# A change to a kernel

A Trainium2 kernel in Tile. Each change is traced through the code before it is run; then its result is given, and at the end why.

## The inputs

From the reference program:

~~~python
D_MODEL = 1024
BATCH = 1
SEQ = 2048
DEPTH = 1
GRID_W = 64
N_HEADS = 8
N_KV_HEADS = 2
HEAD_DIM = 64
GQA_GROUP = N_HEADS // N_KV_HEADS
ATTN_WIDTH = N_HEADS * HEAD_DIM
KV_WIDTH = N_KV_HEADS * HEAD_DIM
LRU_WIDTH = D_MODEL - ATTN_WIDTH
LRU_BLOCKS = 8
LRU_BLOCK = LRU_WIDTH // LRU_BLOCKS
LRU_C = 8.0
LRU_CONV_W = 4
D_FF = 3 * D_MODEL
FFN_CONV_W = 3
Q_BLOCK = 128
ROPE_THETA = 10000.0
EPS = 1e-6
IN_WIDTH = ATTN_WIDTH + 2 * KV_WIDTH + 2 * LRU_WIDTH
kernel_name = "hymba_attn_rglru_convffn_encoder"
_drawn_inputs = setup_inputs
def setup_inputs(seed: int = 0) -> dict:
    key = jax.random.key(seed)
    ks = jax.random.split(key, 32)
    f32 = jnp.float32
    def nrm(k, shape, scale):
        return jax.random.normal(k, shape, f32) * scale
    def gain(k, shape):
        return 1.0 + 0.02 * jax.random.normal(k, shape, f32)
    def lam_init(k):
        u = jax.random.uniform(k, (DEPTH, LRU_WIDTH), f32, 0.9, 0.999)
        a = u ** (1.0 / LRU_C)
        return jnp.log(a) - jnp.log1p(-a)
    L = DEPTH
    return {
        "x": jax.random.normal(ks[0], (BATCH, SEQ, D_MODEL), f32),
        "norm1_g": gain(ks[1], (L, D_MODEL)),
        "w_in": nrm(ks[2], (L, D_MODEL, IN_WIDTH), D_MODEL ** -0.5),
        "q_norm_g": gain(ks[3], (L, HEAD_DIM)),
        "k_norm_g": gain(ks[4], (L, HEAD_DIM)),
        "lru_conv_w": nrm(ks[5], (L, LRU_CONV_W, LRU_WIDTH), LRU_CONV_W ** -0.5),
        "lru_conv_b": nrm(ks[6], (L, LRU_WIDTH), 0.01),
        "wa_f": nrm(ks[7], (L, LRU_BLOCKS, LRU_BLOCK, LRU_BLOCK), LRU_BLOCK ** -0.5),
        "ba_f": nrm(ks[8], (L, LRU_BLOCKS, LRU_BLOCK), 0.01),
        "wx_f": nrm(ks[9], (L, LRU_BLOCKS, LRU_BLOCK, LRU_BLOCK), LRU_BLOCK ** -0.5),
        "bx_f": nrm(ks[10], (L, LRU_BLOCKS, LRU_BLOCK), 0.01),
        "lam_f": lam_init(ks[11]),
        "wa_b": nrm(ks[12], (L, LRU_BLOCKS, LRU_BLOCK, LRU_BLOCK), LRU_BLOCK ** -0.5),
        "ba_b": nrm(ks[13], (L, LRU_BLOCKS, LRU_BLOCK), 0.01),
        "wx_b": nrm(ks[14], (L, LRU_BLOCKS, LRU_BLOCK, LRU_BLOCK), LRU_BLOCK ** -0.5),
        "bx_b": nrm(ks[15], (L, LRU_BLOCKS, LRU_BLOCK), 0.01),
        "lam_b": lam_init(ks[16]),
        "w_out": nrm(ks[17], (L, D_MODEL, D_MODEL), D_MODEL ** -0.5),
        "norm2_g": gain(ks[18], (L, D_MODEL)),
        "w_up": nrm(ks[19], (L, D_MODEL, 2 * D_FF), D_MODEL ** -0.5),
        "up_conv_w": nrm(ks[20], (L, FFN_CONV_W, 2 * D_FF), FFN_CONV_W ** -0.5),
        "up_conv_b": nrm(ks[21], (L, 2 * D_FF), 0.01),
        "w_down": nrm(ks[22], (L, D_FF, D_MODEL), D_FF ** -0.5),
        "final_g": gain(ks[23], (D_MODEL,)),
    }
def setup_inputs(seed=0):
    import zlib
    import numpy as np
    out = dict(_drawn_inputs(seed))
    spreads = {}
    factors = {'norm1_g': 4.126,
     'q_norm_g': 8.0,
     'k_norm_g': 8.0,
     'ba_f': 43.027,
     'bx_f': 40.27,
     'ba_b': 47.772,
     'bx_b': 43.629,
     'norm2_g': 11.763,
     'up_conv_b': 22.38,
     'final_g': 8.447}
    for name, (base, spread) in spreads.items():
        noise = np.random.default_rng([zlib.crc32(name.encode()), seed]).standard_normal(out[name].shape)
        drawn = base * np.exp(spread * noise) if base else spread * noise
        out[name] = __import__('jax').numpy.asarray(drawn.astype(out[name].dtype))
    for name, factor in factors.items():
        out[name] = (out[name] * factor).astype(out[name].dtype)
    return out
~~~

## The kernel

This version passes the check below. Parts that the changes do not touch are left out, as marked.

~~~python
import math
from contextlib import ExitStack
import numpy as np
import concourse.bass as bass
import concourse.tile as tile
from concourse import mybir
from concourse._compat import with_exitstack
F32 = mybir.dt.float32
F32R = mybir.dt.float32r
BF16 = mybir.dt.bfloat16
I32 = mybir.dt.int32
AF = mybir.ActivationFunctionType
ALU = mybir.AluOpType
AX = mybir.AxisListType
PSUM = bass.MemoryType.PSUM
DRAM = bass.MemoryType.DRAM
S = 2048
D = 1024
KT = 8
NB = 4
# ... lines 21 to 23 left out
CT = 4
FT = 24
# ... lines 26 to 32 left out
def advance(g, n):
    for _ in range(n):
        next(g, None)
def tail_part(g, n):
    for _ in range(n):
        next(g, None)
        yield
def chain(*gens):
    for g in gens:
        yield from g
def run_all(*streams):
    live = [[g, 0, n] for g, n in streams if g is not None]
    while live:
        live.sort(key=lambda s: (s[1] + 1) / s[2])
        s = live[0]
        try:
            next(s[0])
            s[1] += 1
        except StopIteration:
            live.remove(s)
@with_exitstack
def block_kernel(ctx, tc, x, g1, wqkv, wxy, qkg, rope, cw, cb, wg, bg, lam, w_out, g2,
                 w_up, ucw, ucb, w_down, gf, ident, out):
    nc = tc.nc
    ACT, DVE, POOL, PE, SP = nc.scalar, nc.vector, nc.gpsimd, nc.tensor, nc.sync
    def dma(out, in_):
        SP.dma_start(out=raw_bits(out), in_=raw_bits(in_))
    const = ctx.enter_context(tc.tile_pool(name="const", bufs=1))
    dram = ctx.enter_context(tc.tile_pool(name="dram", bufs=1, space=DRAM))
    def load_const(name, shape, src):
        t = const.tile(shape, F32, name=name)
        dma(out=t, in_=src)
        return t
    qhi_d = [dram.tile([H * HD, 512], F32R, name=f"qhi_d{c}") for c in range(NB)]
    qlo_d = [dram.tile([H * HD, 512], F32R, name=f"qlo_d{c}") for c in range(NB)]
    khi_d = [dram.tile([128, 512], F32R, name=f"khi_d{c}") for c in range(NB)]
    klo_d = [dram.tile([128, 512], F32R, name=f"klo_d{c}") for c in range(NB)]
    v_d = [dram.tile([128, 4, KV, 128], F32R, name=f"v_d{c}") for c in range(NB)]
    lru_d = [dram.tile([128, 4, S], F32, name=f"lru_d{ct}") for ct in range(CT)]
    o_d = [dram.tile([4, 128, 512], F32, name=f"o_d{c}") for c in range(NB)]
    sig_d = dram.tile([NB * 4, 2, 512], F32, name="sig_d")
    rin_d = dram.tile([NB * 4, 2, 512], F32, name="rin_d")
    x1_d = [dram.tile([4, 128, D], F32, name=f"x1_d{c}") for c in range(NB)]
    h2_d = [dram.tile([128, 2, D], F32R, name=f"h2_d{k}") for k in range(KT)]
    def rsqrt(pool, ss, n, scale, tag):
        v = pool.tile([128, n], F32, tag=f"{tag}v", name=f"{tag}v")
        y = pool.tile([128, n], F32, tag=f"{tag}y", name=f"{tag}y")
        t = pool.tile([128, n], F32, tag=f"{tag}t", name=f"{tag}t")
# ... lines 81 to 87 stand in the diff
        return y
    def split(hi, lo, src, e_hi, e_lo):
        if e_hi is ACT:
            ACT.activation(out=hi, in_=src, func=AF.Copy)
        elif e_hi is POOL:
            POOL.tensor_scalar(hi, src, 1.0, 1.0, ALU.mult, ALU.mult)
# ... lines 94 to 106 stand in the diff
            yield
    with tc.manual_schedule():
        idn = load_const("idn", [128, 128], ident)
        g1_s = load_const("g1_s", [128, KT], g1)
        g2_s = load_const("g2_s", [128, KT], g2)
        rstd1 = const.tile([128, 16], F32, name="rstd1")
        edge = const.tile([128, 2 * KT], F32R, name="edge")
        def opener(stack, side="left"):
            def pool(name, bufs, **kw):
                return stack.enter_context(tc.tile_pool(name=name, bufs=bufs, side=side, **kw))
            return pool
        ph1 = ExitStack()
        pool = opener(ph1)
        hp = pool("hp", 9)
        xp = pool("xp", 4)
        ps_t = pool("ps_t", 2, space=PSUM)
        ps_g = pool("ps_g", 2, space=PSUM)
        phr = ExitStack()
        pool = opener(phr, "right")
        lw = pool("l_w", 1)
# ... lines 127 to 132 stand in the diff
            for r in range(4):
# ... lines 134 to 140 stand in the diff
                    for r in (r0, r0 + 1):
                        junk = t2p.tile([128, D], BF16, tag="gy", name="junk")
                        ACT.activation(out=junk, in_=xt[b][r], func=AF.Square, accum_out=ss[:, r - r0:r - r0 + 1])
                        yield
# ... lines 145 to 160 stand in the diff
        bg_s = lw.tile([128, 4, CT], F32, name="bg_s")
        cw_s = lw.tile([128, CT, 4], F32, name="cw_s")
        cb_s = lw.tile([128, CT], F32, name="cb_s")
        lam_s = lw.tile([128, 2 * CT], F32, name="lam_s")
        w8 = lw.tile([128, 2 * CT], F32, name="w8")
        w8n = lw.tile([128, 2 * CT], F32, name="w8n")
        st = lw.tile([128, CT], F32, name="st")
        def decay():
            a1 = t1.tile([128, 2 * CT], F32, name="la")
            y = t1.tile([128, 2 * CT], F32, name="ly")
            z = t1.tile([128, 2 * CT], F32, name="lz")
            q = t1.tile([128, 2 * CT], F32, name="lq")
            DVE.tensor_scalar(a1, lam_s, -1.0, None, ALU.mult)
            DVE.tensor_tensor(out=a1, in0=a1, in1=lam_s, op=ALU.min)
            ACT.activation(out=y, in_=a1, func=AF.Exp)
            DVE.tensor_scalar(z, y, 2.0, None, ALU.add)
            DVE.reciprocal(out=z, in_=z)
            DVE.tensor_tensor(out=z, in0=z, in1=y, op=ALU.mult)
            DVE.tensor_tensor(out=q, in0=z, in1=z, op=ALU.mult)
            DVE.tensor_scalar(y, q, 1.0 / 17, 1.0 / 15, ALU.mult, ALU.add)
            for c in (13, 11, 9, 7, 5, 3, 1):
                DVE.tensor_tensor(out=y, in0=y, in1=q, op=ALU.mult)
                DVE.tensor_scalar(y, y, 1.0 / c, None, ALU.add)
            DVE.tensor_tensor(out=y, in0=y, in1=z, op=ALU.mult)
            DVE.tensor_scalar(a1, lam_s, -1.0, 0.0, ALU.mult, ALU.max)
            DVE.scalar_tensor_tensor(out=y, in0=y, scalar=2.0, in1=a1, op0=ALU.mult, op1=ALU.add)
            DVE.tensor_scalar(w8, y, 8.0, None, ALU.mult)
            DVE.tensor_scalar(w8n, y, -8.0, None, ALU.mult)
        xr = {}
        def lru(s, e, b):
            n = e - s
            o = s - 512 * b + 4
            for c0 in range(0, CT, 2):
                rt, it, xcs = {}, {}, {}
                for ct in (c0, c0 + 1):
                    xc = t1.tile([128, 512], F32, tag=f"xc{ct % 2}", name="xc")
                    xcs[ct] = xc
                    src = lambda j: xr[b, ct][:, o + j - 2:o + j - 2 + n]
                    POOL.tensor_scalar(xc[:, 0:n], src(0), cw_s[:, ct, 0:1], cb_s[:, ct:ct + 1], ALU.mult, ALU.add)
                    for j in range(1, 4):
                        DVE.scalar_tensor_tensor(out=xc[:, 0:n], in0=src(j), scalar=cw_s[:, ct, j:j + 1],
                                                 in1=xc[:, 0:n], op0=ALU.mult, op1=ALU.add)
                    yield
                for _ in range(6):
                    yield
                for ct in (c0, c0 + 1):
                    for g in range(4):
                        ps = ps_g.tile([128, 512], F32, tag="pg", name="pg")
                        PE.matmul(ps[:, 0:n], lhsT=wg_s[:, g, ct, :], rhs=xcs[ct][:, 0:n], start=True, stop=True)
                        d = t1.tile([128, 512], F32, tag=f"g{g}{ct % 2}", name="gate")
                        ACT.activation(out=d[:, 0:n], in_=ps[:, 0:n], func=AF.Sigmoid, bias=bg_s[:, g, ct:ct + 1])
                        (rt if g % 2 == 0 else it)[ct, g // 2] = d
                        if g % 2:
# ... lines 214 to 327 stand in the diff
            phz = ExitStack()
            ps_q = pool("a_pq", 2, space=PSUM)
            ps_k = pool("a_pk", 2, space=PSUM)
# ... lines 331 to 343 stand in the diff
                tab = s1.tile([128, 2, 2, 4, HD], F32, tag="tab", name="tab")
                for i in range(2):
                    gcos = qkg_s[:, i:i + 1, :].to_broadcast([128, 4, HD])
                    POOL.tensor_tensor(out=tab[:, i, 0], in0=cs[:, 0], in1=gcos, op=ALU.mult)
                    for o in range(2):
                        gs = qkg_s[:, i:i + 1, 32 * (1 - o):32 * (1 - o) + 32].to_broadcast([128, 4, 32])
                        POOL.tensor_tensor(out=tab[:, i, 1, :, 32 * o:32 * o + 32],
                                           in0=cs[:, 1, :, 32 * o:32 * o + 32], in1=gs, op=ALU.mult)
                return tab
            def rope_rows(z, y, tab, i, nh):
                DVE.tensor_tensor(out=z, in0=z, in1=y.to_broadcast([128, nh, HD]), op=ALU.mult)
                t2 = sp_.tile([128, nh, HD], F32, tag="sq", name="t2")
# ... lines 356 to 358 left out
                POOL.tensor_tensor(out=t2.rearrange("p h (o d) -> p h o d", o=2), in0=zs,
                                   in1=sin.to_broadcast([128, nh, 2, 32]), op=ALU.mult)
                DVE.tensor_tensor(out=z, in0=z, in1=cos.to_broadcast([128, nh, HD]), op=ALU.mult)
                DVE.tensor_tensor(out=z, in0=z, in1=t2, op=ALU.add)
            zq_t, zk_t = {}, {}
            def kv_proj(b):
                zk_t[b] = s1.tile([128, 4, 128], F32, tag="zk", name="zk_s")
                ssk = sp_.tile([128, 8], F32, tag="ssk", name="ssk")
                vhl = s1.tile([128, 4, KV, 128], F32R, tag="vhl", name="vhl")
                for r in range(4):
                    rows = slice(r * 128, (r + 1) * 128)
                    ps = ps_k.tile([128, 256], F32, tag="zk", name="zk")
# ... lines 371 to 378 stand in the diff
                    DVE.tensor_reduce(out=ssk[:, r * 2:r * 2 + 2],
                                      in_=sq[:, 0:128].rearrange("p (h d) -> p h d", d=HD), axis=AX.X, op=ALU.add)
                    ACT.activation(out=zk_t[b][:, r, :], in_=ps[:, 0:128], func=AF.Copy)
                    vps = ps[:, 128:256].rearrange("p (g d) -> p g d", d=HD)
                    ACT.activation(out=vhl[:, r, :, 64:128], in_=vps, func=AF.Copy)
                    DVE.tensor_tensor(out=vhl[:, r, :, 0:64], in0=vps, in1=f32(vhl[:, r, :, 64:128]), op=ALU.subtract)
                    yield
                dma(out=v_d[b], in_=vhl)
                zk_t[b, "y"] = rsqrt(sp_, ssk, 8, 1.0 / HD, "r8")
            def to_dram(zs, hi_d, lo_d):
                tp = ps_t.tile([128, 512], F32, tag="tp", name="tz")
                for r in range(4):
                    PE.transpose(tp[:, r * 128:(r + 1) * 128], zs[r], idn)
                th = sp_.tile([128, 512], F32R, tag="th", name="th")
                tl = sp_.tile([128, 512], F32R, tag="tl", name="tl")
                split(th, tl, tp, ACT, DVE)
                dma(out=hi_d, in_=th)
                dma(out=lo_d, in_=tl)
            def k_post(b, tab):
                y = zk_t[b, "y"].rearrange("p (r h o) -> p r h o", r=4, o=1)
                for r in range(4):
                    z = zk_t[b][:, r, :].rearrange("p (h d) -> p h d", d=HD)
                    rope_rows(z, y[:, r], (tab[:, 1, 0, r, :], tab[:, 1, 1, r, :]), 1, 2)
                    yield
                to_dram([zk_t[b][:, r, :] for r in range(4)], khi_d[b], klo_d[b])
                yield
            def q_proj(b):
                ssq = sp_.tile([128, 32], F32, tag="ssq", name="ssq")
                zq_t[b] = []
                for r in range(4):
                    rows = slice(r * 128, (r + 1) * 128)
                    ps = ps_q.tile([128, 512], F32, tag="zq", name="zq")
# ... lines 411 to 418 stand in the diff
                    sq = sp_.tile([128, 512], F32, tag="sq", name="sq")
                    ACT.activation(out=sq, in_=ps, func=AF.Square)
                    DVE.tensor_reduce(out=ssq[:, r * 8:r * 8 + 8], in_=sq.rearrange("p (h d) -> p h d", d=HD),
                                      axis=AX.X, op=ALU.add)
                    z = zps[b % 2 if len(zps) > 1 else 0].tile([128, 512], F32, tag="zq", name="zq_s")
                    ACT.activation(out=z, in_=ps, func=AF.Copy)
                    zq_t[b].append(z)
                    yield
                zq_t[b, "y"] = rsqrt(sp_, ssq, 32, 1.0 / HD, "r32")
            def q_post(b, tab):
                y = zq_t[b, "y"].rearrange("p (r h o) -> p r h o", r=4, o=1)
                for r in range(4):
                    z = zq_t[b][r].rearrange("p (h d) -> p h d", d=HD)
                    rope_rows(z, y[:, r], (tab[:, 0, 0, r, :], tab[:, 0, 1, r, :]), 0, 8)
                    yield
                for p in range(4):
                    to_dram([zq_t[b][r][:, p * 128:(p + 1) * 128] for r in range(4)],
                            qhi_d[b][p * 128:(p + 1) * 128, :], qlo_d[b][p * 128:(p + 1) * 128, :])
                    yield
            tabs = {}
            def load_kv(b):
                cols = slice(b * 512, (b + 1) * 512)
                for g in range(KV):
                    dma(out=ka[g][0:64, cols], in_=khi_d[b][g * 64:(g + 1) * 64, :])
# ... lines 443 to 452 stand in the diff
            zps.append(opener(phz, "right")("a_z2", 4))
            ka = [kvp.tile([128, S], F32R, name=f"ka{g}") for g in range(KV)]
            kb = [kvp.tile([65, S], F32R, name=f"kb{g}") for g in range(KV)]
            vt = kvp.tile([128, 16, KV, 130], F32R, name="vt")
# ... lines 457 to 477 stand in the diff
        wop = pool("d_w", 1)
        lp = pool("d_l", 2)
        mlp = pool("d_ml", 2)
        mp = pool("d_m", 2)
        wo_hi = wop.tile([128, KT, D], F32R, name="wo_hi")
        wo_lo = wop.tile([128, KT, D], F32R, name="wo_lo")
        stb = wop.tile([128, CT], F32, name="stb")
        def split_wo():
            for k in range(KT):
                raw = lp.tile([128, D], F32, tag="l", name="raw")
                dma(out=raw, in_=w_out[:, k, :])
                for j in range(4):
                    cols = slice(j * 256, j * 256 + 256)
                    split(wo_hi[:, k, cols], wo_lo[:, k, cols], raw[:, cols], POOL, POOL)
                    yield
        mix = {}
        def mix_lru(v):
            cols = slice(v * 256, (v + 1) * 256)
            def load(ct):
                t = lp.tile([128, 4, 256], F32, tag="l", name="l")
                dma(out=t, in_=lru_d[ct][:, :, cols])
# ... lines 499 to 501 left out
            for ct in range(CT):
                a, bq, hf, gy = (ld[ct][:, i, :] for i in range(4))
                hb = lp.tile([128, 256], F32, tag="hb", name="hb")
                DVE.tensor_tensor_scan(out=hb[:, ::-1], data0=a[:, ::-1], data1=bq[:, ::-1],
                                       initial=0.0 if v == 2 * NB - 1 else stb[:, ct:ct + 1],
# ... lines 507 to 511 left out
                lo = mlp.tile([128, 256], F32R, tag=f"ml{ct}", name="ml")
# ... lines 513 to 517 left out
        def mix_att(v):
# ... lines 519 to 522 left out
            for p in range(4):
                o = o4[:, p, :]
                hi = mp.tile([128, 256], F32R, tag=f"mh{p}", name="mh")
                lo = mp.tile([128, 256], F32R, tag=f"ml{p}", name="ml")
# ... lines 527 to 529 left out
        with ExitStack() as ph:
# ... lines 531 to 537 left out
            ps_mx = pool("c_pmx", 1, space=PSUM)
            ps_s = pool("c_ps", 3, space=PSUM)
# ... lines 540 to 557 left out
            for i in range(2):
                POOL.memset(zz[i], 0.0)
            POOL.memset(ones, 0.0)
            POOL.memset(ones[:, 64:65], 1.0)
            POOL.memset(f32(ones_r), 0.0)
            POOL.memset(f32(ones_r[:, 64:65]), 1.0)
# ... lines 564 to 567 left out
            def max_step(s):
                u, i = divmod(s, 16)
                if u >= NU:
                    return
                qt, kc = divmod(i, 4)
# ... lines 573 to 579 stand in the diff
                if i == 15:
                    DVE.tensor_reduce(out=zz[u % 2][:, :, 64:65], in_=mxt.pop(u), axis=AX.X, op=ALU.max, negate=True)
            def max_row(u):
                if u >= NU:
                    return
                pb[u] = ps = ps_b.tile([65, 512], F32, tag="b", name="b")
                for qt in range(4):
                    PE.transpose(ps[0:65, qt * 128:(qt + 1) * 128], zz[u % 2][:, qt, :], idn)
                ACT.activation(out=qb[u][64:65, :], in_=ps[64:65, :], func=AF.Copy)
            sps, probs, acc, pa, pb, pair = {}, {}, {}, {}, {}, {}
            def score(s):
# ... lines 591 to 595 left out
                ps = ps_s.tile([128, 512], F32, tag="s", name="s")
                PE.matmul(ps, lhsT=ka[g][:, keys], rhs=qa[u], start=True, stop=False)
                PE.matmul(ps, lhsT=kb[g][:, keys], rhs=qb[u], start=False, stop=True)
                sps[s] = ps
            def prob(s):
                if s >= 16 * NU:
                    return
                ps = sps.pop(s)
# ... lines 604 to 626 left out
            def finish(u):
# ... lines 628 to 635 left out
                rows = slice(half * 64, half * 64 + 64)
# ... lines 637 to 702 left out
        with ExitStack() as ph:
# ... lines 704 to 707 left out
            ps_t = pool("d_pt", 2, space=PSUM)
            ps_m = pool("d_pm", 3, space=PSUM)
            h2 = {1: [h2p.tile([128, 2, HALO], F32R, tag=f"h{k}", name="h2") for k in range(KT)]}
            NV = 2 * NB
            xt, x1t = {}, {}
            def load_x(n):
                if n >= 0:
                    xt[n] = xp.tile([128, D], F32, tag="x", name="x_t")
                    dma(out=xt[n], in_=x[n * 128:(n + 1) * 128, :])
            def emit_out(v):
                ss = sp_.tile([128, 2], F32, tag="ss", name="ss")
                x1t[v] = []
                for r in range(2):
                    n0 = 2 * v + 1 - r
                    rows = slice((1 - r) * 128, (2 - r) * 128)
                    ps = [ps_m.tile([128, 512], F32, tag="po", name="po") for _ in range(2)]
                    x1 = xt.pop(n0)
                    for i in range(2):
                        n = 0
                        for k in (4, 5, 6, 7, 0, 1, 2, 3):
                            hi, lo = mix[v, k]
# ... lines 729 to 744 left out
            def emit_h2(v):
                src = x1t.pop(v)
                for k0 in range(0, KT, 2):
                    tp = ps_t.tile([128, 2, 256], F32, tag="tp", name="tp")
# ... lines 749 to 752 left out
                    if v < 4:
                        st_ = hs.tile([128, 2, 2, 256], F32R, tag="st", name="st")
                    for j in range(2):
                        k = k0 + j
                        if v >= 4:
                            hi, lo = (h2[1][k][:, e, 1 + (v - 4) * 256:257 + (v - 4) * 256] for e in range(2))
                        else:
                            hi, lo = st_[:, j, 0, :], st_[:, j, 1, :]
                        ACT.activation(out=hi, in_=tp[:, j], func=AF.Copy, scale=g2_s[:, k:k + 1])
                        DVE.scalar_tensor_tensor(out=lo, in0=tp[:, j], scalar=g2_s[:, k:k + 1], in1=f32(hi),
                                                 op0=ALU.mult, op1=ALU.subtract)
                        for e, t in enumerate((hi, lo)):
                            if v == 4:
                                POOL.tensor_scalar(edge[:, 2 * k + e:2 * k + e + 1], f32(t[:, 0:1]), 1.0, 1.0, ALU.mult, ALU.mult)
                            if v == 3:
                                POOL.tensor_scalar(h2[1][k][:, e, 0:1], f32(t[:, 255:256]), 1.0, 1.0, ALU.mult, ALU.mult)
# ... lines 769 to 771 left out
            for k in range(KT):
                POOL.memset(f32(h2[1][k][:, :, HALO - 1:HALO]), 0.0)
            for n in (15, 14, 13):
                load_x(n)
            for v in range(NV - 1, -1, -1):
                out_ = emit_out(v)
# ... lines 778 to 789 stand in the diff
                if v == NV - 1:
                    load_x(2 * v - 1)
            run_all((emit_h2(0), 4))
        phw.close()
        with ExitStack() as ph:
            pool = opener(ph)
            rawp = pool("e_raw", 3)
# ... lines 797 to 804 left out
            ps_u = pool("e_pu", 1, space=PSUM)
            ps_d = pool("e_pd", 2, space=PSUM)
# ... lines 807 to 811 left out
            def load_w(i):
                if i >= len(steps):
                    return
                f = steps[i][1]
                wts[i] = []
                for t in (f, FT + f):
                    raw = rawp.tile([128, KT, 128], F32, tag="raw", name="raw")
                    dma(out=raw, in_=w_up[t])
                    hi = wup.tile([128, KT, 128], F32R, tag=f"uh{t // FT}", name="uh")
                    lo = wup.tile([128, KT, 128], F32R, tag=f"ul{t // FT}", name="ul")
                    split(hi, lo, raw, POOL if i else ACT, POOL if i else DVE)
                    wts[i].append((hi, lo))
            def load_wd(i):
# ... lines 825 to 827 left out
                raw = rawp.tile([128, D], F32, tag="raw", name="raw")
                dma(out=raw, in_=w_down[f])
                hi = wdp.tile([128, D], F32R, tag="dh", name="dh")
                lo = wdp.tile([128, D], F32R, tag="dl", name="dl")
# ... lines 832 to 847 left out
            def down(i, r):
# ... lines 849 to 851 left out
                rows = slice(r * 128, (r + 1) * 128)
                d = daccs[h][r]
                for j in range(2):
                    cols = slice(j * 512, (j + 1) * 512)
                    ps = ps_d.tile([128, 512], F32, tag="d", name="d")
# ... lines 857 to 868 left out
            def up(i, t):
                h, f = steps[i]
                whi, wlo = wts[i][t]
                ps = ps_u.tile([128, 3, 512], F32, tag=f"u{t}", name="pu")
# ... lines 873 to 964 left out
def kernel(**inputs):
# ... lines 966 to 970 left out
    AW, KW, LW = 512, 128, 512
# ... lines 972 to 974 left out
    wqkv = ktile(np.concatenate([heads(w[:, :AW]), heads(w[:, AW:AW + KW]), w[:, AW + KW:AW + 2 * KW]], 1))
    wxy = w[:, AW + 2 * KW:].reshape(KT, 128, 2 * CT, 128).transpose(2, 1, 0, 3)
    wg = np.zeros((128, 4, CT, 128), np.float32)
    bg = np.zeros((128, 4, CT), np.float32)
    for g, (m, bias) in enumerate((("wa_f", "ba_f"), ("wx_f", "bx_f"), ("wa_b", "ba_b"), ("wx_b", "bx_b"))):
        for ct in range(CT):
# ... lines 981 to 1007 left out
    for name, v in arrays.items():
        v = np.ascontiguousarray(v)
        feed[f"in_{name}"] = v
        args.append(nc.dram_tensor(f"in_{name}", v.shape, mybir.dt.from_np(v.dtype), kind="ExternalInput").ap())
    args.append(nc.dram_tensor("out_0", (S, D), F32, kind="ExternalOutput").ap())
# ... lines 1013 to 1016 left out
~~~

## The check

Each version is built for the chip and then run in the instruction-level simulator with its race detector on. The run must end, and the outputs must be finite and agree with the reference within bounds. A version can fail by a data race, a semaphore race, a deadlock, NaN or inf, wrong values, a read of memory that it has not written, or a refusal by the build. The simulator fills memory that was never written with NaN and refuses most reads of bytes that still belong to an earlier tile. Tile gives a tile its slot at its first write; tiles of one tag take their slots in the order in which the code first writes them, while other ready work may be reordered; a deadlock over slots is found when the kernel is built.

## Change 1, to the kernel above

~~~diff
--- before.py
+++ after.py
@@ -81,7 +81,7 @@
         DVE.tensor_scalar(v, ss, scale, EPS, ALU.mult, ALU.add)
         DVE.tensor_scalar(t.bitcast(I32), v.bitcast(I32), 1, None, ALU.arith_shift_right)
         DVE.tensor_scalar(y.bitcast(I32), t.bitcast(I32), -1, 0x5F3759DF, ALU.mult, ALU.add)
-        for _ in range(4):
+        for _ in range(3):
             DVE.tensor_tensor(out=t, in0=y, in1=y, op=ALU.mult)
             DVE.scalar_tensor_tensor(out=t, in0=t, scalar=-0.5, in1=v, op0=ALU.mult, op1=ALU.mult)
             DVE.scalar_tensor_tensor(out=y, in0=t, scalar=1.5, in1=y, op0=ALU.add, op1=ALU.mult)
@@ -94,13 +94,16 @@
         else:
             DVE.tensor_copy(hi, src)
         e_lo.tensor_tensor(out=lo, in0=src, in1=f32(hi), op=ALU.subtract)
-    def transposed_split(ps_pool, src, g, dst):
+    def transposed_split(ps_pool, src, g, dst, e_hi):
         for k in range(KT):
             tp = ps_pool.tile([128, 512], F32, tag="tp", name="tp")
             for r in range(4):
                 PE.transpose(tp[:, r * 128:(r + 1) * 128], src[r][:, k * 128:(k + 1) * 128], idn)
             hi, lo, done = dst(k)
-            ACT.activation(out=hi, in_=tp, func=AF.Copy, scale=g[:, k:k + 1])
+            if e_hi is ACT:
+                ACT.activation(out=hi, in_=tp, func=AF.Copy, scale=g[:, k:k + 1])
+            else:
+                DVE.tensor_scalar(hi, tp, g[:, k:k + 1], None, ALU.mult)
             DVE.scalar_tensor_tensor(out=lo, in0=tp, scalar=g[:, k:k + 1], in1=f32(hi), op0=ALU.mult, op1=ALU.subtract)
             if done:
                 done()
@@ -127,6 +130,9 @@
         xrp = pool("l_xr", 6)
         t1 = pool("l_t1", 1)
         t2p = pool("l_t2", 2)
+        rawp = pool("b_raw", 2)
+        phy = ExitStack()
+        wyp = opener(phy, "right")("b_wy", 1)
         xt, hT = {}, {}
         def load_x(b):
             xt[b] = []
@@ -134,7 +140,7 @@
                 t = xp.tile([128, D], F32, tag="x", name="x_t")
                 dma(out=t, in_=x[(b * 4 + r) * 128:(b * 4 + r + 1) * 128, :])
                 xt[b].append(t)
-        def prep(b, first):
+        def prep(b, first, eng):
             for r0 in (0, 2):
                 if first:
                     ss = t2p.tile([128, 2], F32, tag="ss", name="ss")
@@ -145,16 +151,16 @@
                     y = rsqrt(t2p, ss, 2, 1.0 / D, "r2")
                     DVE.tensor_copy(rstd1[:, b * 4 + r0:b * 4 + r0 + 2], y)
                 for r in (r0, r0 + 1):
-                    POOL.tensor_scalar(xt[b][r], xt[b][r], rstd1[:, b * 4 + r:b * 4 + r + 1], 1.0, ALU.mult, ALU.mult)
-                    yield
-        def trans(b, after):
+                    eng.tensor_scalar(xt[b][r], xt[b][r], rstd1[:, b * 4 + r:b * 4 + r + 1], 1.0, ALU.mult, ALU.mult)
+                    yield
+        def trans(b, after, e_hi):
             hT[b] = []
             def dst(k):
                 hi = hp.tile([128, 512], F32R, tag="hi", name="h_hi")
                 lo = hp.tile([128, 512], F32R, tag="lo", name="h_lo")
                 hT[b].append((hi, lo))
                 return hi, lo, None
-            yield from transposed_split(ps_t, xt.pop(b), g1_s, dst)
+            yield from transposed_split(ps_t, xt.pop(b), g1_s, dst, e_hi)
             if after is not None:
                 load_x(after)
         wg_s = lw.tile([128, 4, CT, 128], F32, name="wg_s")
@@ -214,114 +220,135 @@
                             POOL.tensor_tensor(out=d[:, 0:n], in0=d[:, 0:n], in1=xcs[ct][:, 0:n], op=ALU.mult)
                         yield
                 us = {}
-                for ct in (c0, c0 + 1):
-                    for dr in range(2):
-                        r = rt[ct, dr]
-                        u = t1.tile([128, 512], F32, tag=f"u{dr}{ct % 2}", name="u")
-                        sq = t2p.tile([128, 512], F32, tag="sq", name="sq")
-                        w = dr * CT + ct
-                        ACT.activation(out=u[:, 0:n], in_=r[:, 0:n], func=AF.Tanh, scale=w8[:, w:w + 1])
-                        ACT.activation(out=r[:, 0:n], in_=r[:, 0:n], func=AF.Exp, scale=w8n[:, w:w + 1])
-                        DVE.tensor_tensor(out=sq[:, 0:n], in0=r[:, 0:n], in1=r[:, 0:n], op=ALU.mult)
-                        DVE.scalar_tensor_tensor(out=u[:, 0:n], in0=sq[:, 0:n], scalar=1.0, in1=u[:, 0:n],
-                                                 op0=ALU.add, op1=ALU.mult)
-                        us[ct, dr] = u
-                        yield
-                for ct in (c0, c0 + 1):
-                    for dr in range(2):
-                        u = us[ct, dr]
-                        ACT.activation(out=u[:, 0:n], in_=u[:, 0:n], func=AF.Sqrt)
-                        if dr == 0 and s == 0:
-                            DVE.memset(u[:, 0:1], 1.0)
-                        if dr == 1 and e == S:
-                            DVE.memset(u[:, n - 1:n], 1.0)
-                        i = it[ct, dr]
-                        DVE.tensor_tensor(out=i[:, 0:n], in0=i[:, 0:n], in1=u[:, 0:n], op=ALU.mult)
-                        if dr == 0:
-                            hf = t2p.tile([128, 512], F32, tag="hf", name="hf")
-                            DVE.tensor_tensor_scan(out=hf[:, 0:n], data0=rt[ct, 0][:, 0:n], data1=i[:, 0:n],
-                                                   initial=0.0 if s == 0 else st[:, ct:ct + 1],
-                                                   op0=ALU.mult, op1=ALU.add)
-                            if e < S:
-                                DVE.tensor_copy(st[:, ct:ct + 1], hf[:, n - 1:n])
-                            dma(out=lru_d[ct][:, 2, s:e], in_=hf[:, 0:n])
-                        else:
-                            dma(out=lru_d[ct][:, 0, s:e], in_=rt[ct, 1][:, 0:n])
-                            dma(out=lru_d[ct][:, 1, s:e], in_=i[:, 0:n])
-                        yield
+                both = [(ct, dr) for ct in (c0, c0 + 1) for dr in range(2)]
+                for ct, dr in both:
+                    r, w = rt[ct, dr], dr * CT + ct
+                    u = us[ct, dr] = t1.tile([128, 512], F32, tag=f"u{dr}{ct % 2}", name="u")
+                    ACT.activation(out=u[:, 0:n], in_=r[:, 0:n], func=AF.Tanh, scale=w8[:, w:w + 1])
+                    ACT.activation(out=r[:, 0:n], in_=r[:, 0:n], func=AF.Exp, scale=w8n[:, w:w + 1])
+                    yield
+                yield
+                yield
+                for ct, dr in both:
+                    r, u = rt[ct, dr], us[ct, dr]
+                    sq = t2p.tile([128, 512], F32, tag="sq", name="sq")
+                    DVE.tensor_tensor(out=sq[:, 0:n], in0=r[:, 0:n], in1=r[:, 0:n], op=ALU.mult)
+                    DVE.scalar_tensor_tensor(out=u[:, 0:n], in0=sq[:, 0:n], scalar=1.0, in1=u[:, 0:n],
+                                             op0=ALU.add, op1=ALU.mult)
+                    yield
+                yield
+                for ct, dr in both:
+                    u = us[ct, dr]
+                    ACT.activation(out=u[:, 0:n], in_=u[:, 0:n], func=AF.Sqrt)
+                yield
+                yield
+                yield
+                for ct, dr in both:
+                    u, i = us[ct, dr], it[ct, dr]
+                    if dr == 0 and s == 0:
+                        DVE.memset(u[:, 0:1], 1.0)
+                    if dr == 1 and e == S:
+                        DVE.memset(u[:, n - 1:n], 1.0)
+                    DVE.tensor_tensor(out=i[:, 0:n], in0=i[:, 0:n], in1=u[:, 0:n], op=ALU.mult)
+                    if dr == 0:
+                        hf = t2p.tile([128, 512], F32, tag="hf", name="hf")
+                        DVE.tensor_tensor_scan(out=hf[:, 0:n], data0=rt[ct, 0][:, 0:n], data1=i[:, 0:n],
+                                               initial=0.0 if s == 0 else st[:, ct:ct + 1],
+                                               op0=ALU.mult, op1=ALU.add)
+                        if e < S:
+                            DVE.tensor_copy(st[:, ct:ct + 1], hf[:, n - 1:n])
+                        dma(out=lru_d[ct][:, 2, s:e], in_=hf[:, 0:n])
+                    else:
+                        dma(out=lru_d[ct][:, 0, s:e], in_=rt[ct, 1][:, 0:n])
+                        dma(out=lru_d[ct][:, 1, s:e], in_=i[:, 0:n])
+                    yield
         pieces = {0: [(0, 510)], 1: [(510, 1022)], 2: [(1022, 1534)], 3: [(1534, 1790), (1790, 2048)]}
         def lru_of(b):
             for s, e in pieces[b]:
                 yield from lru(s, e, b)
-        with ExitStack() as ph:
-            pool = opener(ph)
-            wp = pool("b_w", 1)
-            rawp = pool("b_raw", 2)
-            ps_m = pool("b_pm", 4, space=PSUM)
-            wx = {}
-            def load_w(ct):
-                raw = rawp.tile([128, KT, 128], F32, tag="raw", name="raw")
-                dma(out=raw, in_=wxy[ct])
-                hi = wp.tile([128, KT, 128], F32R, name=f"wx_hi{ct}")
-                lo = wp.tile([128, KT, 128], F32R, name=f"wx_lo{ct}")
-                split(hi, lo, raw, POOL if ct > 3 else ACT, POOL if ct > 3 else DVE)
-                wx[ct] = hi, lo
-            def project(b, ct):
-                w_hi, w_lo = wx[ct]
-                ps = ps_m.tile([128, 512], F32, tag="pm", name="pm")
-                n = 0
-                for k in range(KT):
-                    hi, lo = hT[b][k]
-                    for lh, rh in ((w_hi, hi), (w_hi, lo), (w_lo, hi)):
-                        PE.matmul(ps, lhsT=lh[:, k, :], rhs=rh, start=n == 0, stop=n == 23)
-                        n += 1
-                    if k % 2:
-                        yield
-                if ct < CT:
-                    t = xrp.tile([128, 517], F32, tag="xr", name="xr")
-                    xr[b, ct] = t
-                    if b == 0:
-                        POOL.memset(t[:, 0:4], 0.0)
-                    else:
-                        POOL.tensor_scalar(t[:, 0:4], xr[b - 1, ct][:, 512:516], 1.0, 1.0, ALU.mult, ALU.mult)
-                    if b == NB - 1:
-                        POOL.memset(t[:, 516:517], 0.0)
-                    ACT.activation(out=t[:, 4:516], in_=ps, func=AF.Copy)
+        phm = ExitStack()
+        ps_m = opener(phm)("b_pm", 4, space=PSUM)
+        phx = ExitStack()
+        wxp = opener(phx)("b_wx", 1)
+        wx = {}
+        def load_w(ct, e_hi=POOL, e_lo=POOL):
+            raw = rawp.tile([128, KT, 128], F32, tag="raw", name="raw")
+            dma(out=raw, in_=wxy[ct])
+            wp = wxp if ct < CT else wyp
+            hi = wp.tile([128, KT, 128], F32R, name=f"wx_hi{ct}")
+            lo = wp.tile([128, KT, 128], F32R, name=f"wx_lo{ct}")
+            split(hi, lo, raw, e_hi, e_lo)
+            wx[ct] = hi, lo
+        def project(b, ct):
+            w_hi, w_lo = wx[ct]
+            ps = ps_m.tile([128, 512], F32, tag="pm", name="pm")
+            n = 0
+            for k in range(KT):
+                hi, lo = hT[b][k]
+                for lh, rh in ((w_hi, hi), (w_hi, lo), (w_lo, hi)):
+                    PE.matmul(ps, lhsT=lh[:, k, :], rhs=rh, start=n == 0, stop=n == 23)
+                    n += 1
+                if k % 2 and k < 7:
+                    yield
+            return ps
+        def emit_xr(b):
+            for ct in range(CT):
+                ps = yield from project(b, ct)
+                t = xrp.tile([128, 517], F32, tag="xr", name="xr")
+                xr[b, ct] = t
+                if b == 0:
+                    POOL.memset(t[:, 0:4], 0.0)
                 else:
-                    gy = t2p.tile([128, 512], F32, tag="gy", name="gy")
-                    ACT.activation(out=gy, in_=ps, func=AF.Gelu_apprx_tanh)
-                    dma(out=lru_d[ct - CT][:, 3, b * 512:(b + 1) * 512], in_=gy)
-                yield
-            def emit_xr(b):
-                for ct in range(CT):
-                    yield from project(b, ct)
-            def emit_yr(b):
-                for ct in range(CT):
-                    yield from project(b, CT + ct)
-            load_x(0)
-            load_w(0)
-            load_w(1)
-            for t, src in ((cw_s, cw), (cb_s, cb), (lam_s, lam), (bg_s, bg)):
-                dma(out=t, in_=src)
-            run_all((chain(prep(0, True), trans(0, None)), 16))
-            for ct in range(2, CT):
-                load_w(ct)
-            dma(out=wg_s, in_=wg)
-            load_x(1)
-            for ct in range(CT, 2 * CT):
-                load_w(ct)
-            decay()
-            run_all((emit_xr(0), 20))
-            for b in range(NB - 1):
-                run_all((chain(emit_yr(b), trans(b + 1, (2, 3, 2)[b]), emit_xr(b + 1)), 48), (prep(b + 1, True), 20),
-                        (lru_of(b), 48))
-            tail = lru_of(NB - 1)
-            run_all((emit_yr(NB - 1), 20), (tail_part(tail, 40), 40), (prep(2, False), 8))
+                    POOL.tensor_scalar(t[:, 0:4], xr[b - 1, ct][:, 512:516], 1.0, 1.0, ALU.mult, ALU.mult)
+                if b == NB - 1:
+                    POOL.memset(t[:, 516:517], 0.0)
+                ACT.activation(out=t[:, 4:516], in_=ps, func=AF.Copy)
+                yield
+        def emit_yr(b):
+            got = []
+            for ct in range(CT):
+                ps = yield from project(b, CT + ct)
+                got.append(ps)
+                yield
+            for ct in range(CT):
+                gy = t2p.tile([128, 512], F32, tag="gy", name="gy")
+                ACT.activation(out=gy, in_=got[ct], func=AF.Gelu_apprx_tanh)
+                dma(out=lru_d[ct][:, 3, b * 512:(b + 1) * 512], in_=gy)
+        load_x(0)
+        load_w(0, ACT, DVE)
+        load_w(1, POOL, POOL)
+        for t, src in ((cw_s, cw), (cb_s, cb), (lam_s, lam), (bg_s, bg)):
+            dma(out=t, in_=src)
+        run_all((chain(prep(0, True, DVE), trans(0, None, DVE)), 16))
+        load_w(2, ACT, DVE)
+        load_w(3, ACT, DVE)
+        dma(out=wg_s, in_=wg)
+        load_x(1)
+        for ct in range(CT, 2 * CT):
+            load_w(ct)
+        decay()
+        run_all((emit_xr(0), 16))
+        for b in range(NB - 1):
+            run_all((chain(emit_yr(b), trans(b + 1, (2, 3, 2)[b], DVE), emit_xr(b + 1)), 40),
+                    (prep(b + 1, True, POOL), 20), (lru_of(b), 74))
+        phx.close()
+        wqp = opener(phx)("a_wq", 1)
+        wq_hi = wqp.tile([128, KT, 512], F32R, name="wq_hi")
+        wq_lo = wqp.tile([128, KT, 512], F32R, name="wq_lo")
+        def load_wq():
+            for k in range(0, KT, 2):
+                raw = rawp.tile([128, 2, 512], F32, tag="raw", name="raw")
+                dma(out=raw, in_=wqkv[:, k:k + 2, 0:512])
+                split(wq_hi[:, k:k + 2, :], wq_lo[:, k:k + 2, :], raw, POOL, POOL)
+                yield
+        tail = lru_of(NB - 1)
+        run_all((emit_yr(NB - 1), 16), (tail_part(tail, 62), 62), (prep(2, False, POOL), 8), (load_wq(), 4))
+        phy.close()
+        phm.close()
         phk = ExitStack()
         with ExitStack() as ph:
             pool = opener(ph)
             wp = pool("a_w", 1)
-            rawp = pool("a_raw", 1)
             s1 = pool("a_s1", 1)
             sp_ = pool("a_s", 2)
             zps = [pool("a_z", 4)]
@@ -331,13 +358,12 @@
             qkg_s = wp.tile([128, 2, HD], F32, name="qkg_s")
             dma(out=qkg_s, in_=qkg)
             DVE.tensor_scalar(qkg_s[:, 0, :], qkg_s[:, 0, :], HD ** -0.5, None, ALU.mult)
-            w_hi = wp.tile([128, KT, 768], F32R, name="w_hi")
-            w_lo = wp.tile([128, KT, 768], F32R, name="w_lo")
-            for c0, c1 in ((512, 768), (0, 256), (256, 512)):
-                for k0 in range(0, KT, 4):
-                    raw = rawp.tile([128, 4, 256], F32, tag="raw", name="raw")
-                    dma(out=raw, in_=wqkv[:, k0:k0 + 4, c0:c1])
-                    split(w_hi[:, k0:k0 + 4, c0:c1], w_lo[:, k0:k0 + 4, c0:c1], raw, DVE if c0 == 512 else ACT, DVE)
+            wk_hi = wp.tile([128, KT, 256], F32R, name="wk_hi")
+            wk_lo = wp.tile([128, KT, 256], F32R, name="wk_lo")
+            for k0 in range(0, KT, 4):
+                raw = rawp.tile([128, 4, 256], F32, tag="raw", name="raw")
+                dma(out=raw, in_=wqkv[:, k0:k0 + 4, 512:768])
+                split(wk_hi[:, k0:k0 + 4, :], wk_lo[:, k0:k0 + 4, :], raw, POOL, POOL)
             def tables(b):
                 cs = s1.tile([128, 2, 4, HD], F32, tag="cs", name="cs")
                 dma(out=cs, in_=rope[:, :, b * 4:b * 4 + 4, :])
@@ -371,8 +397,8 @@
                     n = 0
                     for k in range(KT):
                         hi, lo = hT[b][k]
-                        for lh, rh in ((hi, w_hi), (hi, w_lo), (lo, w_hi)):
-                            PE.matmul(ps, lhsT=lh[:, rows], rhs=rh[:, k, 512:768], start=n == 0, stop=n == 23)
+                        for lh, rh in ((hi, wk_hi), (hi, wk_lo), (lo, wk_hi)):
+                            PE.matmul(ps, lhsT=lh[:, rows], rhs=rh[:, k, :], start=n == 0, stop=n == 23)
                             n += 1
                     sq = sp_.tile([128, 512], F32, tag="sq", name="sq")
                     ACT.activation(out=sq[:, 0:128], in_=ps[:, 0:128], func=AF.Square)
@@ -411,8 +437,8 @@
                     n = 0
                     for k in range(KT):
                         hi, lo = hT[b][k]
-                        for lh, rh in ((hi, w_hi), (hi, w_lo), (lo, w_hi)):
-                            PE.matmul(ps, lhsT=lh[:, rows], rhs=rh[:, k, 0:512], start=n == 0, stop=n == 23)
+                        for lh, rh in ((hi, wq_hi), (hi, wq_lo), (lo, wq_hi)):
+                            PE.matmul(ps, lhsT=lh[:, rows], rhs=rh[:, k, :], start=n == 0, stop=n == 23)
                             n += 1
                         if k % 2 and k < 7:
                             yield
@@ -443,10 +469,10 @@
                     dma(out=ka[g][64:128, cols], in_=klo_d[b][g * 64:(g + 1) * 64, :])
                     dma(out=kb[g][0:64, cols], in_=khi_d[b][g * 64:(g + 1) * 64, :])
                 dma(out=vt[:, b * 4:(b + 1) * 4, :, 0:128], in_=v_d[b])
-            run_all((q_proj(3), 16), (tail_part(tail, 36), 36))
+            run_all((q_proj(3), 16), (tail_part(tail, 60), 60))
+            run_all((kv_proj(3), 4), (tail, 28))
+            run_all((trans(2, 1, ACT), 8))
             tabs[3] = tables(3)
-            run_all((kv_proj(3), 4), (tail, 20))
-            run_all((chain(trans(2, 1), k_post(3, tabs[3])), 13), (q_post(3, tabs[3]), 8))
             phr.close()
             rpool = opener(phk, "right")
             kvp = rpool("c_kv", 1)
@@ -457,21 +483,21 @@
             for g in range(KV):
                 POOL.memset(f32(kb[g][64:65, :]), 1.0)
             POOL.memset(f32(vt[:, :, :, 128:130]), 1.0)
-            load_kv(3)
-            kpost = None
             for b in (2, 1, 0):
-                run_all((q_proj(b), 16), (chain(kpost, qtr) if kpost else None, 9), (prep(b - 1, False) if b else None, 4))
-                if kpost:
-                    load_kv(b + 1)
+                post = chain(k_post(b + 1, tabs[b + 1]), q_post(b + 1, tabs[b + 1]))
+                run_all((q_proj(b), 16), (post, 13), (prep(b - 1, False, POOL) if b else None, 4))
+                load_kv(b + 1)
                 tabs[b] = tables(b)
-                qp_ = q_post(b, tabs[b])
-                run_all((chain(kv_proj(b), trans(b - 1, b - 2 if b > 1 else None)) if b else kv_proj(b), 12),
-                        (tail_part(qp_, 4), 4 if b else 12))
-                kpost, qtr = k_post(b, tabs[b]), qp_
-            run_all((kpost, 5))
+                if b:
+                    run_all((kv_proj(b), 4))
+                    run_all((trans(b - 1, b - 2 if b > 1 else None, ACT), 8))
+            qp_ = q_post(0, tabs[0])
+            run_all((kv_proj(0), 4), (tail_part(qp_, 4), 4))
+            run_all((k_post(0, tabs[0]), 5))
             load_kv(0)
-            run_all((qtr, 4))
+            run_all((qp_, 4))
             phz.close()
+        phx.close()
         ph1.close()
         phw = ExitStack()
         pool = opener(phw)
@@ -573,7 +599,10 @@
                 kc = 3 - kc
                 if i == 0:
                     mxt[u] = ap_.tile([128, 4, 4], F32, tag="mxt", name="mxt")
-                ps = ps_mx.tile([128, 512], F32, tag="mx", name="mx")
+                if s < 16 and s % 4:
+                    ps = ps_s.tile([128, 512], F32, tag="s", name="mx")
+                else:
+                    ps = ps_mx.tile([128, 512], F32, tag="mx", name="mx")
                 PE.matmul(ps, lhsT=qa[u][:, qt * 128:(qt + 1) * 128], rhs=ka[group(u)][:, kc * 512:(kc + 1) * 512],
                           start=True, stop=True)
                 DVE.tensor_reduce(out=mxt[u][:, qt, kc:kc + 1], in_=ps, axis=AX.X, op=ALU.max)
@@ -778,12 +807,15 @@
                 nxt = chain(mix_lru(v - 1), mix_att(v - 1)) if v else None
                 if v:
                     next(nxt)
-                advance(out_, 6)
+                advance(out_, 4)
+                if v:
+                    advance(nxt, 2)
+                advance(out_, 2)
                 h2_ = emit_h2(v + 1) if v + 1 < NV else None
                 run_all((h2_, 4), (tail_part(out_, 4), 4))
                 if v < NV - 1:
                     load_x(2 * v - 1)
-                run_all((nxt, 9), (tail_part(out_, 7), 7))
+                run_all((nxt, 7), (tail_part(out_, 6), 6))
                 for _ in out_:
                     pass
                 load_x(2 * v - 2)
~~~

### Trace

**1. The hunks in order.**
- `rsqrt`: Newton loop 4 to 3.
- `transposed_split`, `prep`, `trans`: engine arguments added.
- `rawp` moves to the right stack inside `phr`; new right pool `b_wy`.
- `lru`: four sub-loops instead of two, same tags `u..`, `sq`, `hf`.
- `wx` split over `b_wx` and `b_wy`. `emit_yr` holds four `pm` banks, then does the Gelus.
- `phx` closes and reopens as `a_wq`; `load_wq` is new; `w_hi/w_lo` become `wq_*` and `wk_*`.
- Attention order: `q_post(3)` and `k_post(3)` move into the `b` loop beside `q_proj(2)`.
- `max_step` borrows tag `s` for part of the first 16 steps.
- Output loop: pacing of `out_` and `nxt`.

**2. `rsqrt`.** Do three Newton steps lose accuracy? The magic-constant start is off by at most about 3.4e-2. The error goes to about 1.5 e²: 1.8e-3, then 4.7e-6, then below fp32 rounding. Three suffice.

**3. Engines.** `DVE.tensor_scalar(hi, tp, g[:, k:k + 1], None, ALU.mult)` has one PSUM input, a per-partition scalar and an SBUF output. The PSUM page allows VectorE to read PSUM. `eng` is DVE or POOL on SBUF tiles only. All are legal.

**4. `prep` against `trans`.** Both touch `xt[b+1]` in one `run_all`. `prep` with `first` yields 8 times, and its eighth step has key 8/20 = 0.400. `emit_yr` now yields 4 per `ct` (k = 1, 3, 5, then one), 16 in all, so `trans` starts in step 17 at key 17/40 = 0.425. The scaling is written first; it closes with one step to spare.

**5. `emit_yr` banks.** `ps_m` has 4 bufs. The four `got` tiles fill it, and the Gelus follow before any further `pm` tile. `emit_xr` tiles are released by their copies in code emitted earlier. No cycle.

**6. `lru`.** Yields per `c0`: 2 + 6 + 8 + 4 + 2 + 4 + 1 + 3 + 4 = 34. For `b=3` the two pieces give 136, consumed as 62, 60 and the remainder through `(tail, 28)`, which runs to exhaustion before `phr.close()`. The four `u` tags differ over `both`. `sq` is consumed in the iteration that writes it. `xr[b+1, 2]` takes the slot of `xr[b, 0]` (six bufs), which `lru(b)` reads in step 1. Nothing is left open.

**7. Space.** Per partition, at the opening of the attention pools.
- Left: const 704, `hp` 36864, `xp` 16384, `a_wq` 32768 = 86720.
- `a_w` 512 + 16384 = 16896; `a_s1` 2048 + 4096 + 2048 + 4096 = 12288; `a_s` 2 × 6784 = 13568; `a_z` 8192. Together 50944.
- Right: `l_w` 8480, `l_xr` 12480, `l_t1` 28800, `l_t2` 12544, `b_raw` 8192 = 70496.

The total is 208160 of about 208 KiB, the 224 KiB less 16 KiB of the Trainium skill's SBUF page. It fits by about 4,700 bytes. PSUM: `ps_t` 2, `ps_g` 2, `a_pq` 2, `a_pk` 2 = 8 banks once `phm` is closed.

**8. Pool lifetimes.** `b_wy` is on top of the right stack at `phy.close()`. `a_wq` opens before the `ph` pools and closes after them. The last `rawp` use is the `wk` load, before `phr.close()`. `emit_xr(3)` runs before `phx.close()`. All are in order.

**9. `hT` slots.** `hp` has 9 per tag. `trans(2, 1, ACT)` now follows `q_proj(3)` and `kv_proj(3)` entirely, so every reader of `hT[3]` is already emitted. Good.

**10. `zq` slots.** Does `q_proj(2)` still find free `zq` slots now that `q_post(3)` has moved? The tile line is `z = zps[b % 2 if len(zps) > 1 else 0].tile([128, 512], F32, tag="zq", name="zq_s")`.
- At `run_all((q_proj(3), 16), ...)`, `zps = [pool("a_z", 4)]` has one member. `zq_t[3]` therefore takes all four slots of `a_z`.
- `zps.append(opener(phz, "right")("a_z2", 4))` comes after `phr.close()`, which is after `q_proj(3)`.
- In the loop with `b = 2`, `b % 2` is 0, so `q_proj(2)` asks `a_z` again.

Before the change `q_post(3, tabs[3])` ran to its end ahead of the loop, so `a_z` was free. Now it sits inside `post`.

**11. The emission order by hand.** `run_all((q_proj(2), 16), (post, 13), ...)`. `q_proj` makes its first `z` in step 4, key 4/16 = 0.25. `post` steps 1 to 5 are `k_post`. `q_post(3)` rows are steps 6 to 9, keys 0.46 to 0.69, and its four `to_dram` calls are steps 10 to 13, keys 0.77 to 1.0. Each `to_dram` p reads `zq_t[3][r]` for all r, so no `a_z` slot is released until step 13. By then all four `z` of `q_proj(2)` (keys 0.25, 0.5, 0.75, 1.0) stand in the code, or tie with it at the end.

**12. Is that only a delay?** The code is under `tc.manual_schedule()`, so the streams `run_all` weaves set each engine's order.
- ACT: `ACT.activation(out=z, in_=ps, func=AF.Copy)` for r = 0 waits for `zq_t[3][0]` to be released.
- That release needs the `PE.transpose` reads of `to_dram` for p = 3.
- On PE, the `q_proj(2)` matmuls for r = 2 (from key 9/16) precede those transposes. They need a third `zq` bank of `ps_q`, which has 2 bufs, and the r = 0 bank is freed only by the blocked copy.
- The `split(th, tl, tp, ACT, DVE)` of the same `to_dram` calls is behind the blocked copy on ACT as well, with `ps_t` and `th` at 2 bufs.

The Trainium skill's PSUM page calls the ScalarE queue strict FIFO and says matmuls start and complete in program order. Neither queue can pass its head. The cycle is closed.

**13. Does the other pool help?** `b = 1` uses `a_z2` and `b = 0` uses `a_z`. Those alternate correctly, and only the 3-to-2 step collides. If the scheduler were free to hoist `q_post(3)`, its ropes and transposes could run first, but the manual schedule speaks against that.

**14. Remaining places.** `max_step` uses tag `s` only for `s < 16` with `s % 4` nonzero; each tile is consumed by the following `tensor_reduce`, and the surrounding prologue is left out. The output-loop pacing depends on left-out bodies of `emit_out`, and nothing printed breaks it.

**15. Weighing.** The one fault found is the `a_z` slot cycle between `q_proj(2)` and the moved `q_post(3)`. It does not depend on timing, and a slot deadlock is found when the kernel is built, ahead of any value check. The forecast is a deadlock. The remaining doubt is whether the manual schedule might let `q_post(3)` overtake.

Verdict before the run: it deadlocks (chance of passing: 6 in 100).

### Result

The version deadlocked.

~~~text
DeadlockException: Deadlock detected!
Tile zq_s_3046 (needed by I-3047, InstActivation from kernel.py::450) is waiting for a slot of tag 'zq' of pool 'a_z' (bufs=4); all of that tag's slots are held by zq_s_2478, zq_s_2558, zq_s_2624, zq_s_2702.
Tile zq_3106 (needed by I-3107, InstMatmult from kernel.py::441) is waiting for a slot of tag 'zq' (without tag= or offset=, a tile's tag is its name) of pool 'a_pq' (bufs=2); all of that tag's slots are held by zq_3003, zq_3054.
If the tiles on a line above must be live at the same time, raise bufs= for their tag or give some of them another tag.
  line 1045, in kernel: with tile.TileContext(nc) as tc:
~~~

## Trying a fix

Step 10 found this fault. `zq_s_3046` is the first `z` of `q_proj(2)`; the four holders are `zq_t[3]` in `a_z`. `zq_3106` then lacks a `ps_q` bank behind the blocked I-3047. A repair can give block 2 the idle `a_z2` and keep alternating.

~~~diff
--- before.py
+++ after.py
@@ -447,5 +447,5 @@
                     DVE.tensor_reduce(out=ssq[:, r * 8:r * 8 + 8], in_=sq.rearrange("p (h d) -> p h d", d=HD),
                                       axis=AX.X, op=ALU.add)
-                    z = zps[b % 2 if len(zps) > 1 else 0].tile([128, 512], F32, tag="zq", name="zq_s")
+                    z = zps[(b + 1) % 2].tile([128, 512], F32, tag="zq", name="zq_s")
                     ACT.activation(out=z, in_=ps, func=AF.Copy)
                     zq_t[b].append(z)
~~~

Blocks 3, 2, 1, 0 now take `a_z`, `a_z2`, `a_z`, `a_z2`. `q_proj(b)` never shares a pool with `q_post(b + 1)`, and `q_post(b + 2)` is exhausted before its slots are asked for. `q_proj(3)` uses index 0 while `zps` has one member. No space is added. The single `tab` and `zk` slots are requested only after `post` ends. The left-out output and score code, which the deadlock may have hidden, is the main remaining risk. Chance of passing: 88 in 100.

The patched version passed the check.

The run confirms that the new index removes the slot cycle, and no second fault appeared; the patched version was not run on a chip. The patch cures the fault, adds no order of its own and gives up no part of the change. The printed code shows no other place to mend. The forecast's "requested only after `post` ends" holds for blocks 2, 1 and 0; `tables(3)` and `kv_proj(3)` stand before the first `post`.

## Why change 1 failed

The deciding rule is the one stated with the check: a tile takes its slot at its first write, in code order, so when all of its tag's slots are held, the release that it needs must not wait behind that write. In the passing kernel the same index line was safe, because `(q_post(3, tabs[3]), 8)` ended before the loop, and the later blocks alternated between the two pools.

On a chip. The build stops while the instructions are being ordered, so no program exists and nothing reaches a chip.

The trace in hindsight. Steps 10 to 12 decided the case and hold: index 0 for `b = 2`, the last `to_dram` at 13/13, and the third `a_pq` bank wanted from 9/16.

The doubt in steps 13 and 15, whether the manual schedule might let `q_post(3)` overtake, was a guess about the builder; the result settles that it does not. Step 14 rested partly on left-out lines. The patched version passed with the other edits as they stand, so neither the pacing nor the borrowed `s` tag is a fault under the check, though no run tested either alone.

To carry over. When a consumer is moved later, to interleave with the next block's producer, work out which pool each block index selects, including a block made before the second pool exists, and where two neighbouring blocks share slots, check that each slot the later block needs is released by work that does not wait behind its first write.
